# A change to a kernel

A Trainium2 kernel in Tile. Each change is traced through the code before it is run; then its result is given, and at the end why.

## The inputs

From the reference program:

~~~python
D_MODEL = 1024
BATCH = 1
SEQ = 512
DEPTH = 1
HEAD_DIM = 64
A_HEADS = 8
B_HEADS = 8
IDX_HEADS = 8
IDX_DIM = 64
DILATED_PATTERNS = ((128, 1), (512, 4), (2048, 16))
TOPK_MAX = 256
D_A = A_HEADS * HEAD_DIM
D_B = B_HEADS * HEAD_DIM
D_FF = ((8 * D_MODEL + 767) // 768) * 256
ROPE_THETA = 10000.0
RMS_EPS = 1e-6
BLOCK = 128
ATTN_SCALE = HEAD_DIM ** -0.5
IDX_SCALE = (IDX_DIM ** -0.5) * (IDX_HEADS ** -0.5)
IN_SPLITS = (D_A, D_A, D_A, D_B, HEAD_DIM, HEAD_DIM, IDX_HEADS * IDX_DIM, IDX_DIM, IDX_HEADS, D_MODEL, D_MODEL)
IN_OFFSETS = tuple(int(o) for o in np.cumsum(IN_SPLITS)[:-1])
D_IN = int(sum(IN_SPLITS))
kernel_name = 'hybrid_dilated_dsa_gated_block'
_drawn_inputs = setup_inputs
def setup_inputs(seed: int = 0) -> dict:
    key = jax.random.key(seed)
    ks = jax.random.split(key, 12)
    f32 = jnp.float32
    def dense(k, shape, fan_in):
        return jax.random.normal(k, shape, f32) * fan_in ** -0.5
    def gain(k, shape):
        return 1.0 + 0.02 * jax.random.normal(k, shape, f32)
    return {
        'x': jax.random.normal(ks[0], (BATCH, SEQ, D_MODEL), f32),
        'norm_mix': gain(ks[1], (DEPTH, D_MODEL)),
        'w_in': dense(ks[2], (DEPTH, D_MODEL, D_IN), D_MODEL),
        'w_up_a': dense(ks[3], (DEPTH, D_A, D_MODEL), D_A),
        'w_up_b': dense(ks[4], (DEPTH, D_B, D_MODEL), D_B),
        'w_out': dense(ks[5], (DEPTH, D_MODEL, D_MODEL), D_MODEL),
        'norm_ffn': gain(ks[6], (DEPTH, D_MODEL)),
        'w_gate': dense(ks[7], (DEPTH, D_MODEL, D_FF), D_MODEL),
        'w_up': dense(ks[8], (DEPTH, D_MODEL, D_FF), D_MODEL),
        'w_down': dense(ks[9], (DEPTH, D_FF, D_MODEL), D_FF),
        'norm_final': gain(ks[10], (D_MODEL,)),
    }
def setup_inputs(seed=0):
    import zlib
    import numpy as np
    out = dict(_drawn_inputs(seed))
    spreads = {}
    factors = {'norm_mix': 4.492, 'norm_ffn': 3.75, 'norm_final': 2.921}
    for name, (base, spread) in spreads.items():
        noise = np.random.default_rng([zlib.crc32(name.encode()), seed]).standard_normal(out[name].shape)
        drawn = base * np.exp(spread * noise) if base else spread * noise
        out[name] = __import__('jax').numpy.asarray(drawn.astype(out[name].dtype))
    for name, factor in factors.items():
        out[name] = (out[name] * factor).astype(out[name].dtype)
    return out
~~~

## The kernel

This version passes the check below.

~~~python
import math
from contextlib import ExitStack, contextmanager
import numpy as np
import concourse.bass as bass
import concourse.tile as tile
from concourse import mybir
from concourse._compat import with_exitstack
from concourse.masks import make_identity
F32 = mybir.dt.float32
F32R = mybir.dt.float32r
AF = mybir.ActivationFunctionType
ALU = mybir.AluOpType
P = 128
T = 512
D = 1024
KT = D // P
NB = T // P
HD = 64
NH = 8
DFF = 2816
NF = DFF // P
D_IN = 4808
TOPK = 128
EPS = 1e-6
NEG = -1.0e30
LOWEST = -3.0e38
ATTN_SCALE = HD ** -0.5
IDX_SCALE = (64 ** -0.5) * (8 ** -0.5)
QA, KA, VA, QB, KB, VB, QI, KI, WI, GA, GB = (
    0, 512, 1024, 1536, 2048, 2112, 2176, 2688, 2752, 2760, 3784)
@with_exitstack
def hybrid_block(ctx: ExitStack, tc: tile.TileContext, x, norm_mix, w_in, w_up_a, w_up_b, w_out,
                 norm_ffn, w_gate, w_up, w_down, norm_final, c_rope, c_mask, out):
    nc = tc.nc
    x2 = x.rearrange("b t d -> (b t) d")
    out2 = out.rearrange("b t d -> (b t) d")
    win, wua, wub, wo = w_in[0], w_up_a[0], w_up_b[0], w_out[0]
    wg, wu, wd = w_gate[0], w_up[0], w_down[0]
    const = ctx.enter_context(tc.tile_pool(name="const", bufs=1))
    kp = ctx.enter_context(tc.tile_pool(name="kp", bufs=1))
    small = ctx.enter_context(tc.tile_pool(name="small", bufs=4))
    at_stack = ExitStack()
    wp = at_stack.enter_context(tc.tile_pool(name="wp", bufs=1))
    ap = at_stack.enter_context(tc.tile_pool(name="ap", bufs=1))
    levels = {}
    @contextmanager
    def level(n):
        saved = tc.cur_priority
        tc.cur_priority = levels.get(n, 1000000 * n)
        try:
            yield
        finally:
            levels[n] = tc.cur_priority
            tc.cur_priority = saved
    def k2(dt=F32, name="k2"):
        return kp.tile([P, 512], dt, tag="k2", bufs=K2, name=name)
    K2 = 41
    RAW, WB = 5, 8
    RAW2, WB2 = 5, 8
    NFP = 12
    TKL = 4
    VAB = 3
    LOWB = 1
    PRE = 1
    PLO = [(0, 1)]
    PLOA = (1, 0, 1, 1)
    YB = 4
    DOTF = 1.5
    ident = const.tile([P, P], F32, name="ident")
    make_identity(nc, ident)
    warm = const.tile([P, 1], F32, name="warm")
    nc.scalar.activation(warm, ident[:, 0:1], AF.Sqrt)
    xs = []
    tc.cur_priority = 1000000
    def load_x(b):
        halves = []
        for h in range(2):
            t = k2(name=f"x_{b}_{h}")
            nc.sync.dma_start(t, x2[b * P:(b + 1) * P, h * 512:(h + 1) * 512])
            halves.append(t)
        return halves
    WMAX = 512
    cnt = [0]
    def chunk(src, cols, kts=KT, per=2, pool_lo=None):
        res = []
        n = sum(c for _, c in cols)
        sv = src.rearrange("(k p) c -> p k c", p=P)
        for k0 in range(0, kts, per):
            a = min(per, kts - k0)
            raw = wp.tile([P, WMAX], F32, tag="raw", bufs=RAW, name="raw")[:, :a * n].rearrange("p (a c) -> p a c", a=a)
            o = 0
            for c0, cn in cols:
                nc.sync.dma_start(raw[:, :, o:o + cn], sv[:, k0:k0 + a, c0:c0 + cn])
                o += cn
            hi = wp.tile([P, WMAX], F32R, tag="whi", bufs=WB, name="whi")[:, :a * n].rearrange("p (a c) -> p a c", a=a)
            lo = wp.tile([P, WMAX], F32R, tag="wlo", bufs=WB, name="wlo")[:, :a * n].rearrange("p (a c) -> p a c", a=a)
            nc.scalar.activation(hi, raw, AF.Copy)
            cnt[0] += 1
            who = pool_lo or PLO[0]
            eng = nc.gpsimd if who[cnt[0] % len(who)] else nc.vector
            eng.tensor_tensor(lo, raw, hi.bitcast(F32), op=ALU.subtract)
            for j in range(a):
                res.append((hi[:, j], lo[:, j]))
        return res
    def mm3(o, l, r, start, stop):
        nc.tensor.matmul(o, l[0], r[0], start=start, stop=False)
        nc.tensor.matmul(o, l[0], r[1], start=False, stop=False)
        nc.tensor.matmul(o, l[1], r[0], start=False, stop=stop)
    ps_stack = ExitStack()
    ps = ps_stack.enter_context(tc.tile_pool(name="ps", bufs=1, space=bass.MemoryType.PSUM))
    def acc(name="acc"):
        return ps.tile([P, 512], F32, tag="acc", bufs=3, name=name)
    def trp(name="tr"):
        return ps.tile([P, 512], F32, tag="tr", bufs=2, name=name)
    def sps(name="s"):
        return ps.tile([P, 512], F32, tag="s", bufs=3, name=name)
    gs = const.tile([16, P], F32, name="gs")
    nc.sync.dma_start(gs[0:8, :], norm_mix.rearrange("o (k p) -> (o k) p", p=P))
    nc.sync.dma_start(gs[8:16, :], norm_ffn.rearrange("o (k p) -> (o k) p", p=P))
    xs.append(load_x(0))
    W_I1 = chunk(win, [(QI, 256)], pool_lo=(0,))
    for b in range(1, NB):
        xs.append(load_x(b))
    rope = const.tile([P, NB, 2, HD], F32, name="rope")
    nc.sync.dma_start(rope, c_rope)
    gp = trp("gp")
    nc.tensor.transpose(gp[:, :16], gs, ident[:16, :16])
    gT = const.tile([P, 16], F32, name="gT")
    nc.vector.tensor_copy(gT, gp[:, :16])
    def rstd_of(ss, n, name, r=None):
        v = small.tile([P, n], F32, tag="rstd_v", name=f"{name}_v")
        nc.vector.tensor_scalar(v, ss, 1.0 / D, EPS, op0=ALU.mult, op1=ALU.add)
        s = small.tile([P, n], F32, tag="rstd_s", name=f"{name}_s")
        nc.scalar.activation(s, v, AF.Sqrt)
        r = const.tile([P, n], F32, name=f"{name}_r") if r is None else r
        nc.vector.reciprocal(s, s)
        t = small.tile([P, n], F32, tag="rstd_t", name=f"{name}_t")
        for i in range(2):
            if n == 1:
                nc.vector.scalar_tensor_tensor(t, s, v, s, op0=ALU.mult, op1=ALU.mult)
            else:
                nc.vector.tensor_tensor(t, s, s, op=ALU.mult)
                nc.vector.tensor_tensor(t, t, v, op=ALU.mult)
            nc.vector.tensor_scalar(t, t, -0.5, 1.5, op0=ALU.mult, op1=ALU.add)
            nc.vector.tensor_tensor(r if i else s, s, t, op=ALU.mult)
        return r
    def row_bcast(r, name, alloc, pool=None):
        p_ = alloc("rb")
        for b in range(NB):
            nc.tensor.transpose(p_[:, b * P:(b + 1) * P], r[:, b:b + 1].to_broadcast([P, P]), ident)
        t = pool.tile([P, 512], F32, name=name) if pool else k2(name=name)
        nc.vector.tensor_copy(t, p_)
        return t
    hT = [(k2(F32R, f"hTh{k}"), k2(F32R, f"hTl{k}")) for k in range(KT)]
    rs1 = const.tile([P, NB], F32, name="rs1")
    def load_hT(b):
        with level(0):
            turn_x(b)
        ssh = small.tile([P, 2], F32, name="ssh")
        for h in range(2):
            jk = ap.tile([P, 512], F32, tag="sm", bufs=4, name="junk")
            nc.scalar.activation(jk, xs[b][h], AF.Square, accum_out=ssh[:, h:h + 1])
        ss = small.tile([P, 1], F32, name="ss1")
        nc.vector.tensor_tensor(ss, ssh[:, 0:1], ssh[:, 1:2], op=ALU.add)
        rstd_of(ss, 1, f"rs1{b}", rs1[:, b:b + 1])
    def turn_x(b):
        for kk in range(0, KT, 4):
            p_ = (trp if b % 2 else sps)("xT")
            for j in range(4):
                k = kk + j
                nc.tensor.transpose(p_[:, j * P:(j + 1) * P], xs[b][k // 4][:, (k % 4) * P:(k % 4 + 1) * P], ident)
            for j in range(4):
                k = kk + j
                hi, lo = hT[k]
                nc.scalar.activation(hi[:, b * P:(b + 1) * P], p_[:, j * P:(j + 1) * P], AF.Copy, scale=gT[:, k:k + 1])
                nc.vector.scalar_tensor_tensor(lo[:, b * P:(b + 1) * P], p_[:, j * P:(j + 1) * P], gT[:, k:k + 1],
                                               hi[:, b * P:(b + 1) * P].bitcast(F32), op0=ALU.mult, op1=ALU.subtract)
    queue = []
    debt = [0.0]
    def fill(us):
        debt[0] += us
        with level(3):
            while queue and debt[0] > 0:
                cost, part = queue.pop(0)
                part()
                debt[0] -= cost
        if not queue:
            debt[0] = min(debt[0], 0.0)
    def drain(until=0):
        with level(3):
            while len(queue) > until:
                queue.pop(0)[1]()
        debt[0] = 0.0
    def proj_parts(get_w, n, b, done, alloc=None):
        p_ = []
        def part(k0):
            if k0 == 0:
                p_.append(acc("proj"))
            W = get_w()
            for k in range(k0, k0 + 4):
                hi, lo = hT[k]
                mm3(p_[0][:, :n], (hi[:, b * P:(b + 1) * P], lo[:, b * P:(b + 1) * P]), W[k], k == 0, k == KT - 1)
            if k0 + 4 == KT:
                done(p_[0])
        return [(12 * n / 2400, lambda k0=k0: part(k0)) for k0 in (0, 4)]
    def lazily(make):
        got = []
        def get():
            if not got:
                got.append(make())
            return got[0]
        return get
    def rope_to(z, src, nh, b):
        r = rs1[:, b:b + 1]
        s3 = src.rearrange("p (h d) -> p h d", d=HD)
        if nh <= 4:
            t1 = k2(name="t1")
            t1, t2 = t1[:, :nh * HD], t1[:, 256:256 + nh * HD]
        else:
            t1, t2 = k2(name="t1")[:, :nh * HD], k2(name="t2")[:, :nh * HD]
        t13 = t1.rearrange("p (h d) -> p h d", d=HD)
        t23 = t2.rearrange("p (h d) -> p h d", d=HD)
        C = rope[:, b, 0, :].unsqueeze(1).to_broadcast([P, nh, HD])
        Sn = rope[:, b, 1, 0:32].unsqueeze(1).to_broadcast([P, nh, 32])
        Sp = rope[:, b, 1, 32:64].unsqueeze(1).to_broadcast([P, nh, 32])
        nc.vector.scalar_tensor_tensor(t13, s3, r, C, op0=ALU.mult, op1=ALU.mult)
        nc.vector.scalar_tensor_tensor(t23[:, :, 0:32], s3[:, :, 32:64], r, Sn, op0=ALU.mult, op1=ALU.mult)
        nc.vector.scalar_tensor_tensor(t23[:, :, 32:64], s3[:, :, 0:32], r, Sp, op0=ALU.mult, op1=ALU.mult)
        nc.gpsimd.tensor_tensor(z, t1, t2, op=ALU.add)
    HALF = [slice(0, 64), slice(64, 128)]
    def heads_T(zs, slot, name):
        p_ = acc(name)
        for b in range(NB):
            nc.tensor.transpose(p_[:, b * P:(b + 1) * P], zs[b][:, slot * P:(slot + 1) * P], ident)
        return p_
    def queries_T(zs, slot, name):
        p_ = heads_T(zs, slot, name)
        q = [k2(F32R, f"{name}{h}") for h in range(2)]
        for h, (r, o) in enumerate((HALF, HALF[::-1])):
            nc.scalar.activation(q[h][r, :], p_[r, :], AF.Copy)
            nc.vector.tensor_tensor(q[h][o, :], p_[r, :], q[h][r, :].bitcast(F32), op=ALU.subtract)
        return q
    def key_T(zs, slot, name):
        p_ = heads_T(zs, slot, name)
        hi, lo = k2(F32R, name + "h"), k2(F32R, name + "l")
        nc.scalar.activation(hi, p_, AF.Copy)
        nc.vector.tensor_tensor(lo, p_, hi.bitcast(F32), op=ALU.subtract)
        return (hi, hi), lo
    def keys_T(zs, slot, name):
        p_ = heads_T(zs, slot, name)
        hi, lo = [k2(F32R, f"{name}{h}") for h in range(2)], k2(F32R, name + "l")
        for h, r in enumerate(HALF):
            nc.scalar.activation(hi[h][r, :], p_[r, :], AF.Copy)
            nc.scalar.activation(hi[h][HALF[1 - h], :], p_[r, :], AF.Copy)
            nc.vector.tensor_tensor(lo[r, :], p_[r, :], hi[h][r, :].bitcast(F32), op=ALU.subtract)
        return hi, lo
    def mqa_parts(base, get_w1, extra, res, tiles):
        n2 = 328 if extra == "wi" else 384
        zs = lazily(lambda: [k2(name=f"z1_{b}") for b in range(2)] + [k2(name=f"z2_{b}") for b in range(NB)])
        z1 = lambda b: zs()[b // 2][:, (b % 2) * 256:(b % 2 + 1) * 256]
        z2 = lambda b: zs()[2 + b][:, :384]
        get_w2 = lazily(lambda: chunk(win, [(base + 256, n2)], per=1))
        def done1(p_, b):
            rope_to(z1(b), p_[:, :256], 4, b)
        def done2(p_, b):
            rope_to(z2(b)[:, :320], p_[:, :320], 5, b)
            nc.gpsimd.tensor_copy(z2(b)[:, 320:384], z2(b)[:, 256:320])
            if extra == "wi":
                nc.vector.tensor_scalar(tiles[:, b, :], p_[:, 320:328], rs1[:, b:b + 1], IDX_SCALE, op0=ALU.mult, op1=ALU.mult)
            else:
                v = tiles()
                nc.scalar.activation(v[:, b, 0:64], p_[:, 320:384], AF.Copy, scale=rs1[:, b:b + 1])
                nc.vector.scalar_tensor_tensor(v[:, b, 64:128], p_[:, 320:384], rs1[:, b:b + 1],
                                               v[:, b, 0:64].bitcast(F32), op0=ALU.mult, op1=ALU.subtract)
        first = [proj_parts(get_w1, 256, b, lambda p_, b=b: done1(p_, b)) for b in range(NB)]
        second = [proj_parts(get_w2, n2, b, lambda p_, b=b: done2(p_, b)) for b in range(NB)]
        def turn(i, z, slot):
            return [(0.43, lambda: res.__setitem__(i, (queries_T if i else key_T)([z(b) for b in range(NB)], slot, f"mqa{i}")))]
        return (first, second, [turn(1, z1, 0), turn(2, z1, 1)], [turn(0, z2, 2), turn(3, z2, 0), turn(4, z2, 1)])
    va = {}
    def va_parts(c):
        get_w = lazily(lambda: chunk(win, [(VA + 256 * c, 256)]))
        def done(p_, b):
            for pr in (2 * c, 2 * c + 1):
                if b == 0:
                    va[pr] = ap.tile([P, NB, 2, P], F32R, tag="va", bufs=VAB, name=f"va{pr}")
                src = p_[:, pr % 2 * P:(pr % 2 + 1) * P].rearrange("p (s d) -> p s d", s=2)
                vh, vl = va[pr][:, b, :, 0:64], va[pr][:, b, :, 64:128]
                nc.scalar.activation(vh, src, AF.Copy, scale=rs1[:, b:b + 1])
                nc.vector.scalar_tensor_tensor(vl, src, rs1[:, b:b + 1], vh.bitcast(F32), op0=ALU.mult, op1=ALU.subtract)
        return [proj_parts(get_w, 256, b, lambda p_, b=b: done(p_, b)) for b in range(NB)]
    qkA = {}
    def qka_parts(pr):
        get_w = lazily(lambda: chunk(win, [(QA + P * pr, P), (KA + P * pr, P)]))
        zs = lazily(lambda: [k2(name=f"zA{b}") for b in range(2)])
        z = lambda b: zs()[b // 2][:, (b % 2) * 256:(b % 2 + 1) * 256]
        def turn():
            qkA[pr] = [turn([z(b) for b in range(NB)], s, f"qk{s}A{pr}") for s, turn in enumerate((queries_T, keys_T))]
        return ([proj_parts(get_w, 256, b, lambda p_, b=b: rope_to(z(b), p_[:, :256], 4, b)) for b in range(NB)],
                [(0.86, turn)])
    def gate_parts(base, c, store):
        get_w = lazily(lambda: chunk(win, [(base + c * 256, 256)]))
        def part(m, k0, p_):
            if k0 == 0:
                p_.append(acc("gate"))
            W = get_w()
            for k in range(k0, k0 + 2):
                l = (W[k][0][:, m * P:(m + 1) * P], W[k][1][:, m * P:(m + 1) * P])
                mm3(p_[0], l, hT[k], k == 0, k == KT - 1)
            if k0 + 2 == KT:
                t = k2(name="gate")
                nc.vector.tensor_tensor(t, p_[0], rb1[0], op=ALU.mult)
                nc.scalar.activation(t, t, AF.Tanh, scale=0.5)
                store.append(t)
        res = []
        for m in range(2):
            p_ = []
            res.append([(6 * 512 / 2400, lambda m=m, k0=k0, p_=p_: part(m, k0, p_)) for k0 in range(0, KT, 2)])
        return res
    def flat(*lists):
        return [x for l in lists for x in l]
    def qk(o, q, k, half, b, w):
        r = HALF[half]
        qs = slice(b * P, (b + 1) * P)
        return [(o[:, :w], q[half][:, qs], k[0][half][:, :w]), (o[:, :w], q[half][r, qs], k[1][r, :w])]
    def qk_units(units, name):
        tiles = [sps(name) for _ in units]
        mms = [qk(t, q, k, half, b, (b + 1) * P) for t, (q, k, half, b) in zip(tiles, units)]
        for i in range(2):
            for m in mms:
                nc.tensor.matmul(*m[i], start=i == 0, stop=i == 1)
        return tiles
    zero = const.tile([P, P], F32, name="zero")
    nc.gpsimd.memset(zero, 0.0)
    maskb = {0: const.tile([P, P], F32, name="maskb0")}
    nc.gpsimd.affine_select(out=maskb[0], in_=zero, compare_op=ALU.is_ge, fill=NEG, base=0,
                            pattern=[[-1, P]], channel_multiplier=1)
    top, cur = {}, {}
    def topk_rounds(r0, r1):
        for r in range(r0, r1):
            for b in (3, 2, 1):
                w = (b + 1) * P
                src = score[b] if r == 0 else cur[b]
                nc.vector.max(top[b][:, 8 * r:8 * r + 8], src[:, :w])
            if r < TOPK // 8 - 1:
                for b in (3, 2, 1):
                    w = (b + 1) * P
                    src = score[b] if r == 0 else cur[b]
                    nc.vector.match_replace(cur[b][:, :w], top[b][:, 8 * r:8 * r + 8], src[:, :w], LOWEST)
    def topk_mask(b):
        w = (b + 1) * P
        thr = top[b][:, TOPK - 1:TOPK]
        need = small.tile([P, 1], F32, name="need")
        e0 = ap.tile([P, TOPK], F32, tag="e0", bufs=1, name="e0")
        nc.vector.tensor_scalar(e0, top[b], thr, None, op0=ALU.is_equal, op1=ALU.add, accum_out=need)
        eq = ap.tile([P, 512], F32, tag="eq", bufs=1, name="eq")[:, :w]
        nc.vector.tensor_scalar(eq, score[b][:, :w], thr, None, op0=ALU.is_equal)
        cs = cur[b][:, :w]
        nc.vector.tensor_tensor_scan(cs, eq, eq, 0.0, op0=ALU.add, op1=ALU.bypass)
        nc.vector.scalar_tensor_tensor(eq, cs, need, eq, op0=ALU.is_le, op1=ALU.mult)
        nc.vector.scalar_tensor_tensor(eq, score[b][:, :w], thr, eq, op0=ALU.is_gt, op1=ALU.add)
        nc.vector.tensor_scalar(score[b][:, :w], eq, 1.0, -NEG, op0=ALU.subtract, op1=ALU.mult)
        maskb[b] = score[b]
    PTW = 3 * 384 + 512
    def pt_view(t, j0, n, c0, c):
        v = bass.AP(tensor=t.tensor, offset=t.offset + j0 * 384 + c0, ap=[t.ap[0], [384, n], [1, c]])
        return v
    class Head:
        def __init__(self, q, k, half, mask, v, store):
            self.q, self.k, self.half, self.mask, self.v, self.store = q, k, half, mask, v, store
            self.ph = self.pl = None
        def softmax(self, p_, b):
            w = (b + 1) * P
            sm = ap.tile([P, 512], F32, tag="sm", bufs=4, name="sm")[:, :w]
            st = small.tile([P, 3], F32, name="st", bufs=8)
            nc.vector.tensor_tensor_reduce(sm, p_[:, :w], self.mask(b), -ATTN_SCALE, 3.0e38, ALU.add, ALU.min, st[:, 0:1])
            nc.scalar.activation(sm, sm, AF.Exp, bias=st[:, 0:1], scale=-1.0, accum_out=st[:, 1:2])
            nc.vector.reciprocal(st[:, 2:3], st[:, 1:2])
            nc.gpsimd.tensor_scalar(sm, sm, st[:, 2:3], 1.0, op0=ALU.mult, op1=ALU.mult)
            return sm
        def turn(self, sm, b):
            if self.ph is None:
                self.ph = ap.tile([P, PTW], F32R, tag="pth", bufs=2, name="pth")
                self.pl = ap.tile([P, PTW], F32R, tag="ptl", bufs=2, name="ptl")
            t_ = trp("pT")
            for j in range(b + 1):
                nc.tensor.transpose(t_[:, j * P:(j + 1) * P], sm[:, j * P:(j + 1) * P], ident)
            oh = pt_view(self.ph, 0, b + 1, b * P, P)
            ol = pt_view(self.pl, 0, b + 1, b * P, P)
            t3 = t_[:, :(b + 1) * P].rearrange("p (j c) -> p j c", c=P)
            nc.scalar.activation(oh, t3, AF.Copy)
            nc.vector.tensor_tensor(ol, t3, oh.bitcast(F32), op=ALU.subtract)
        def values(self):
            y = sps("y")
            for j in range(NB):
                ph, pl = (t[:, j * 512:j * 384 + 512] for t in (self.ph, self.pl))
                v = self.v(j)
                if j == NB - 1:
                    nc.tensor.matmul(y[0:64, j * P:], v[:, 0:64], pl, start=False, stop=False)
                nc.tensor.matmul(y[:, j * P:], v, ph, start=j == 0, stop=j == NB - 1)
                if j < NB - 1:
                    nc.tensor.matmul(y[0:64, j * P:], v[:, 0:64], pl, start=False, stop=False)
            low = ap.tile([64, 512], F32, tag="low", bufs=LOWB, name="low")
            nc.scalar.activation(low, y[64:128, :], AF.Copy)
            nc.vector.tensor_tensor(self.store(), y[0:64, :], low, op=ALU.add)
    heads = {}
    turning, ready = [], []
    def attn_step(t, make, us):
        units = []
        for half, u in ((0, t), (1, t - 2)):
            if 0 <= u < 32:
                if u % 4 == 0:
                    heads[half] = make(u // 4, half)
                units.append((heads[half], 3 - u % 4))
        with level(2):
            if units:
                tiles = qk_units([(h.q, h.k, h.half, b) for h, b in units], "sc")
            for h in ready:
                h.values()
            ready.clear()
            new = [(h, h.softmax(p_, b), b) for (h, b), p_ in zip(units, tiles)] if units else []
            for h, sm, b in turning:
                h.turn(sm, b)
                if b == 0:
                    ready.append(h)
            turning[:] = new
        fill(us)
    def split(y):
        yh, yl = k2(F32R, "yh"), k2(F32R, "yl")
        nc.scalar.activation(yh, y, AF.Copy)
        nc.vector.tensor_tensor(yl, y, yh.bitcast(F32), op=ALU.subtract)
        return yh, yl
    yA, yB = {}, {}
    mA, mB, mT = [], [], []
    vb = lazily(lambda: ap.tile([P, NB, P], F32R, name="vb"))
    def head_of(pr, half):
        rows = HALF[half]
        def store():
            if half == 0:
                if pr < 4:
                    yA[pr] = kp.tile([P, 512], F32, tag="y", bufs=YB, name=f"A{pr}y")
                else:
                    yB[pr - 4] = ap.tile([P, 512], F32, tag="eq" if pr == 7 else "cur", bufs=1 if pr == 7 else 3, name=f"B{pr}y")
            return (yA[pr] if pr < 4 else yB[pr - 4])[rows, :]
        if pr < 4:
            q, k = qkA[pr]
            return Head(q, k, half, lambda b: lc[:, (3 - b) * P:], lambda j: va[pr][:, j, half], store)
        return Head(bT[pr - 3], bT[0], half, lambda b: maskb[b][:, :(b + 1) * P], lambda j: vb()[:, j], store)
    pe_order = ExitStack()
    pe_order.enter_context(tc.manual_schedule(engines={mybir.EngineType.PE}))
    wis = const.tile([P, NB, 8], F32, name="wis")
    idxT, bT = {}, {}
    first, second, turn1, turn2 = mqa_parts(QI, lambda: W_I1, "wi", idxT, wis)
    V0, (P0, TP0) = va_parts(0), qka_parts(0)
    load_hT(0)
    load_hT(1)
    queue += first[0]
    drain()
    load_hT(2)
    queue += first[1]
    drain()
    load_hT(3)
    queue += flat(first[2], first[3], second[0], turn1[0], second[1], turn1[1], second[2], second[3], V0[0], turn2[0], V0[1], turn2[1], turn2[2])
    drain()
    rb1 = [row_bcast(rs1, "rb1", acc)]
    lc = const.tile([P, 512], F32, name="lc")
    nc.sync.dma_start(lc, c_mask)
    queue += flat(V0[2], V0[3], *P0)
    score = {}
    for b in (3, 2, 1):
        w = (b + 1) * P
        score[b] = sc = ap.tile([P, 512], F32, tag="score", bufs=3, name=f"score{b}")
        for hp in range(4):
            for s, p_ in enumerate(qk_units([(idxT[1 + hp], idxT[0], s, b) for s in range(2)], "dots")):
                h = 2 * hp + s
                rl = ap.tile([P, 512], F32, tag="sm", bufs=4, name="relu")
                nc.scalar.activation(rl[:, :w], p_[:, :w], AF.Relu)
                if h == 0:
                    nc.vector.tensor_scalar(sc[:, :w], rl[:, :w], wis[:, b, h:h + 1], None, op0=ALU.mult)
                else:
                    nc.vector.scalar_tensor_tensor(sc[:, :w], rl[:, :w], wis[:, b, h:h + 1], sc[:, :w], op0=ALU.mult, op1=ALU.add)
            fill(DOTF)
        nc.gpsimd.affine_select(out=sc[:, b * P:w], in_=sc[:, b * P:w], compare_op=ALU.is_ge, fill=LOWEST, base=0,
                                pattern=[[-1, P]], channel_multiplier=1)
    drain()
    for b in (3, 2, 1):
        top[b] = const.tile([P, TOPK], F32, name=f"top{b}")
        cur[b] = ap.tile([P, 512], F32, tag="cur", bufs=3, name=f"cur{b}")
    with level(TKL):
        topk_rounds(0, TOPK // 8)
        for b in (3, 2, 1):
            topk_mask(b)
    PLO[0] = PLOA
    parts = []
    (P1, T1), (P2, T2), (P3, T3) = [qka_parts(pr) for pr in (1, 2, 3)]
    V1 = va_parts(1)
    first, second, turn1, turn2 = mqa_parts(QB, lazily(lambda: chunk(win, [(QB, 256)])), "vb", bT, vb)
    G = [gate_parts(base, c, store) for base, store in ((GA, mA), (GB, mB)) for c in range(4)]
    queue += flat(P1[0], TP0, P1[1], P1[2], P1[3], P2[0], T1, P2[1], P2[2], P2[3], P3[0], T2, P3[1], P3[2], P3[3], V1[0], T3, V1[1], V1[2], V1[3],
                  first[0], first[1], first[2], first[3], second[0], turn1[0], second[1], turn1[1], second[2], second[3], G[0][0], turn2[0], turn2[1], turn2[2], G[0][1])
    for g in G[1:]:
        queue += flat(*g)
    total = len(queue)
    until = {4: total - queue.index(T1[0]) - 1, 8: total - queue.index(T2[0]) - 1, 12: total - queue.index(T3[0]) - 1,
             16: total - queue.index(turn2[2][0]) - 1}
    drain(total - queue.index(P1[PRE][-1]) - 1)
    costs = sum(c for c, _ in queue[:len(queue) - until[16]])
    qa = costs / 16
    qb = sum(c for c, _ in queue[len(queue) - until[16]:]) / 18
    for t in range(36):
        if t in until and len(queue) > until[t]:
            drain(until[t])
        attn_step(t, head_of, qa if t < 16 else qb)
    with level(2):
        for h in ready:
            h.values()
    drain()
    pe_order.close()
    def up_tile(W, y, m, p_):
        for k in range(4):
            l = (W[k][0][:, m * P:(m + 1) * P], W[k][1][:, m * P:(m + 1) * P])
            mm3(p_, l, y[k], k == 0, k == 3)
        return p_
    at_stack.close()
    ps_stack.close()
    tc.cur_priority = 8000000
    ps2 = ctx.enter_context(tc.tile_pool(name="ps2", bufs=8, space=bass.MemoryType.PSUM))
    wp = ctx.enter_context(tc.tile_pool(name="wp2", bufs=1))
    fp = ctx.enter_context(tc.tile_pool(name="fp", bufs=1))
    RAW, WB = RAW2, WB2
    def acc(name="o"):
        return ps2.tile([P, 512], F32, tag="o", bufs=7, name=name)
    def acc8(name):
        return ps2.tile([P, 512], F32, tag="o8", bufs=1, name=name)
    PLO[0] = (0, 1)
    x1 = [load_x(b) for b in range(NB)]
    yA = [split(yA[i]) for i in range(4)]
    for c in range(4):
        U = chunk(wua, [(c * 256, 256)], kts=4)
        for j in range(2):
            t = mA[2 * c + j]
            u_ = up_tile(U, yA, j, acc("up"))
            nc.vector.scalar_tensor_tensor(t, t, 1.0, u_, op0=ALU.add, op1=ALU.mult)
    yB = [split(yB[i]) for i in range(4)]
    for c in range(4):
        U = chunk(wub, [(c * 256, 256)], kts=4)
        for j in range(2):
            m = 2 * c + j
            t, t2 = mA[m], mB[m]
            u_ = up_tile(U, yB, j, acc("up"))
            nc.vector.scalar_tensor_tensor(t2, t2, 1.0, u_, op0=ALU.add, op1=ALU.mult)
            nc.vector.tensor_tensor(t, t, t2, op=ALU.add)
            hi, lo = k2(F32R, f"mh{m}"), k2(F32R, f"ml{m}")
            nc.scalar.activation(hi, t, AF.Copy)
            nc.vector.tensor_tensor(lo, t, hi.bitcast(F32), op=ALU.subtract)
            mT.append((hi, lo))
    ssh2 = const.tile([P, NB, 2], F32, name="ssh2")
    h2 = []
    for h in range(2):
        W = chunk(wo, [(512 * h, 512)], per=1)
        po = [acc("x1") for b in range(NB)]
        for k in range(KT):
            for b in range(NB):
                mm3(po[b], (mT[k][0][:, b * P:(b + 1) * P], mT[k][1][:, b * P:(b + 1) * P]), W[k], k == 0, k == KT - 1)
        for b in range(NB):
            nc.vector.scalar_tensor_tensor(x1[b][h], po[b], 0.5, x1[b][h], op0=ALU.mult, op1=ALU.add)
        for k in range(4 * h, 4 * h + 4):
            t_ = acc("x1T")
            for b in range(NB):
                nc.tensor.transpose(t_[:, b * P:(b + 1) * P], x1[b][h][:, (k % 4) * P:(k % 4 + 1) * P], ident)
            hi, lo = k2(F32R, f"h2h{k}"), k2(F32R, f"h2l{k}")
            nc.scalar.activation(hi, t_, AF.Copy, scale=gT[:, 8 + k:9 + k])
            nc.vector.scalar_tensor_tensor(lo, t_, gT[:, 8 + k:9 + k], hi.bitcast(F32), op0=ALU.mult, op1=ALU.subtract)
            h2.append((hi, lo))
        for b in range(NB):
            jk = k2(name="junk")
            nc.scalar.activation(jk, x1[b][h], AF.Square, accum_out=ssh2[:, b, h:h + 1])
    ss2 = const.tile([P, NB], F32, name="ss2")
    nc.vector.tensor_tensor(ss2, ssh2[:, :, 0], ssh2[:, :, 1], op=ALU.add)
    rs2 = rstd_of(ss2, NB, "rs2")
    rb2 = row_bcast(rs2, "rb2", acc8, fp)
    gF = fp.tile([P, D], F32, name="gF")
    actT = []
    for f in range(0, NF, 2):
        G = []
        W = chunk(wg, [(f * P, 256)])
        for j in range(2):
            p_ = acc("g")
            for k in range(KT):
                mm3(p_, (W[k][0][:, j * P:(j + 1) * P], W[k][1][:, j * P:(j + 1) * P]), h2[k], k == 0, k == KT - 1)
            g = fp.tile([P, 512], F32, tag="g", bufs=3, name="g")
            nc.vector.tensor_tensor(g, p_, rb2, op=ALU.mult)
            nc.scalar.activation(g, g, AF.Silu)
            G.append(g)
        W = chunk(wu, [(f * P, 256)])
        for j in range(2):
            p_ = acc("u")
            for k in range(KT):
                mm3(p_, (W[k][0][:, j * P:(j + 1) * P], W[k][1][:, j * P:(j + 1) * P]), h2[k], k == 0, k == KT - 1)
            u = fp.tile([P, 512], F32, tag="u", bufs=2, name="u")
            nc.vector.tensor_tensor(u, p_, rb2, op=ALU.mult)
            nc.vector.tensor_tensor(u, u, G[j], op=ALU.mult)
            if f < NFP:
                hi, lo = fp.tile([P, 512], F32R, name=f"ah{f + j}"), fp.tile([P, 512], F32R, name=f"al{f + j}")
            else:
                hi, lo = [(kp.tile([P, 512], F32R, tag="y", bufs=YB, name=f"a{n}{f + j}") if f + j >= NF - 4 else k2(F32R, f"a{n}{f + j}")) for n in "hl"]
            nc.scalar.activation(hi, u, AF.Copy)
            nc.vector.tensor_tensor(lo, u, hi.bitcast(F32), op=ALU.subtract)
            actT.append((hi, lo))
    nc.sync.dma_start(gF, bass.AP(tensor=norm_final.tensor, offset=norm_final.offset, ap=[[0, P], [1, D]]))
    po = {(b, h): (acc8 if (b, h) == (0, 0) else acc)(f"o{b}{h}") for b in range(NB) for h in range(2)}
    LAST = 4
    W = {}
    for f in range(NF):
        for h in range(2):
            W[f, h] = chunk(wd[f * P:(f + 1) * P], [(512 * h, 512)], kts=1, per=1)[0]
        if f < NF - LAST:
            for b in range(NB):
                for h in range(2):
                    mm3(po[b, h], (actT[f][0][:, b * P:(b + 1) * P], actT[f][1][:, b * P:(b + 1) * P]), W[f, h], f == 0, False)
    for b in range(NB):
        ss = small.tile([P, 2], F32, name="ss3")
        for h in range(2):
            for f in range(NF - LAST, NF):
                mm3(po[b, h], (actT[f][0][:, b * P:(b + 1) * P], actT[f][1][:, b * P:(b + 1) * P]), W[f, h], False, f == NF - 1)
            o = x1[b][h]
            nc.vector.tensor_tensor(o, po[b, h], o, op=ALU.add)
            jk = fp.tile([P, 512], F32, tag="g", bufs=3, name="jk")
            nc.scalar.activation(jk, o, AF.Square, accum_out=ss[:, h:h + 1])
            nc.gpsimd.tensor_tensor(o, o, gF[:, h * 512:(h + 1) * 512], op=ALU.mult)
        ss3 = small.tile([P, 1], F32, name="ss3s")
        nc.vector.tensor_tensor(ss3, ss[:, 0:1], ss[:, 1:2], op=ALU.add)
        rs3 = rstd_of(ss3, 1, f"rs3_{b}")
        nc.vector.tensor_scalar(x1[b][0], x1[b][0], rs3, None, op0=ALU.mult)
        nc.sync.dma_start(out2[b * P:(b + 1) * P, 0:512], x1[b][0])
        nc.scalar.activation(x1[b][1], x1[b][1], AF.Copy, scale=rs3)
        nc.sync.dma_start(out2[b * P:(b + 1) * P, 512:1024], x1[b][1])
def _constants():
    half = HD // 2
    inv = (10000.0 ** (-np.arange(half) / half)).astype(np.float32)
    ang = np.arange(T, dtype=np.float32)[:, None] * inv[None, :]
    c, s = np.cos(ang.astype(np.float64)), np.sin(ang.astype(np.float64))
    tab = np.stack([np.concatenate([c, c], 1), np.concatenate([-s, s], 1)], 1).astype(np.float32)
    tab = np.ascontiguousarray(tab.reshape(NB, P, 2, HD).transpose(1, 0, 2, 3))
    d = 384 + np.arange(P)[:, None] - np.arange(512)[None, :]
    n = (d <= 128).astype(int) + (d % 4 == 0) + (d % 16 == 0)
    n[d < 0] = 0
    mask = np.where(n > 0, np.log(np.maximum(n, 1)) / ATTN_SCALE, NEG).astype(np.float32)
    return tab, mask
_INS = ['x', 'norm_mix', 'w_in', 'w_up_a', 'w_up_b', 'w_out', 'norm_ffn', 'w_gate', 'w_up', 'w_down', 'norm_final']
_OUTS = [((1, 512, 1024), 'float32')]
def kernel(**inputs):
    import concourse.bacc as _bacc
    from concourse.bass_utils import run_bass_kernel_spmd as _run
    nc = _bacc.Bacc("TRN2", target_bir_lowering=False, num_devices=1)
    arrays, args = {}, []
    c_rope, c_mask = _constants()
    given = {name: np.ascontiguousarray(inputs[name]) for name in _INS}
    given.update(c_rope=c_rope, c_mask=c_mask)
    for name, a in given.items():
        arrays[f"in_{name}"] = a
        args.append(nc.dram_tensor(f"in_{name}", a.shape, mybir.dt.from_np(a.dtype), kind="ExternalInput").ap())
    for i, (shape, dtype) in enumerate(_OUTS):
        args.append(nc.dram_tensor(f"out_{i}", shape, mybir.dt.from_np(np.dtype(dtype)), kind="ExternalOutput").ap())
    with tile.TileContext(nc) as tc:
        hybrid_block(tc, *args)
    r = _run(nc, [arrays], core_ids=[0])
    return r.results[0]["out_0"]
~~~

## The check

Each version is built for the chip and then run in the instruction-level simulator with its race detector on. The run must end, and the outputs must be finite and agree with the reference within bounds. A version can fail by a data race, a semaphore race, a deadlock, NaN or inf, wrong values, a read of memory that it has not written, or a refusal by the build. The simulator fills memory that was never written with NaN and refuses most reads of bytes that still belong to an earlier tile. Tile gives a tile its slot at its first write; tiles of one tag take their slots in the order in which the code first writes them, while other ready work may be reordered; a deadlock over slots is found when the kernel is built.

## Change 1, to the kernel above

~~~diff
--- before.py
+++ after.py
@@ -30,7 +30,7 @@
     0, 512, 1024, 1536, 2048, 2112, 2176, 2688, 2752, 2760, 3784)
 @with_exitstack
 def hybrid_block(ctx: ExitStack, tc: tile.TileContext, x, norm_mix, w_in, w_up_a, w_up_b, w_out,
-                 norm_ffn, w_gate, w_up, w_down, norm_final, c_rope, c_mask, out):
+                 norm_ffn, w_gate, w_up, w_down, norm_final, c_rope, c_ropeT, c_mask, out):
     nc = tc.nc
     x2 = x.rearrange("b t d -> (b t) d")
     out2 = out.rearrange("b t d -> (b t) d")
@@ -61,7 +61,8 @@
     TKL = 4
     VAB = 3
     LOWB = 1
-    PRE = 1
+    PRE = 3
+    RT1, RT2, RT3 = 1, 0, 0
     PLO = [(0, 1)]
     PLOA = (1, 0, 1, 1)
     YB = 4
@@ -121,8 +122,10 @@
     W_I1 = chunk(win, [(QI, 256)], pool_lo=(0,))
     for b in range(1, NB):
         xs.append(load_x(b))
-    rope = const.tile([P, NB, 2, HD], F32, name="rope")
+    rope = k2(name="rope").rearrange("p (b s d) -> p b s d", b=NB, s=2)
     nc.sync.dma_start(rope, c_rope)
+    ropeT = ap.tile([P, 2, 512], F32, name="ropeT")
+    nc.sync.dma_start(ropeT, c_ropeT)
     gp = trp("gp")
     nc.tensor.transpose(gp[:, :16], gs, ident[:16, :16])
     gT = const.tile([P, 16], F32, name="gT")
@@ -228,55 +231,104 @@
         nc.vector.scalar_tensor_tensor(t23[:, :, 32:64], s3[:, :, 0:32], r, Sp, op0=ALU.mult, op1=ALU.mult)
         nc.gpsimd.tensor_tensor(z, t1, t2, op=ALU.add)
     HALF = [slice(0, 64), slice(64, 128)]
+    HALF = [slice(0, 64), slice(64, 128)]
+    def queries(z, name):
+        q = [k2(F32R, f"{name}{h}") for h in range(2)]
+        for h, (r, o) in enumerate((HALF, HALF[::-1])):
+            nc.scalar.activation(q[h][r, :], z[r, :], AF.Copy)
+            nc.vector.tensor_tensor(q[h][o, :], z[r, :], q[h][r, :].bitcast(F32), op=ALU.subtract)
+        return q
+    def key_pair(z, name):
+        hi, lo = k2(F32R, name + "h"), k2(F32R, name + "l")
+        nc.scalar.activation(hi, z, AF.Copy)
+        nc.vector.tensor_tensor(lo, z, hi.bitcast(F32), op=ALU.subtract)
+        return (hi, hi), lo
+    def keys(z, name, heads=(0, 1)):
+        hi, lo = [None, None], k2(F32R, name + "l")
+        for h in heads:
+            r = HALF[h]
+            hi[h] = k2(F32R, f"{name}{h}")
+            nc.scalar.activation(hi[h][r, :], z[r, :], AF.Copy)
+            nc.scalar.activation(hi[h][HALF[1 - h], :], z[r, :], AF.Copy)
+            nc.vector.tensor_tensor(lo[r, :], z[r, :], hi[h][r, :].bitcast(F32), op=ALU.subtract)
+        return hi, lo
     def heads_T(zs, slot, name):
         p_ = acc(name)
         for b in range(NB):
             nc.tensor.transpose(p_[:, b * P:(b + 1) * P], zs[b][:, slot * P:(slot + 1) * P], ident)
         return p_
-    def queries_T(zs, slot, name):
-        p_ = heads_T(zs, slot, name)
-        q = [k2(F32R, f"{name}{h}") for h in range(2)]
-        for h, (r, o) in enumerate((HALF, HALF[::-1])):
-            nc.scalar.activation(q[h][r, :], p_[r, :], AF.Copy)
-            nc.vector.tensor_tensor(q[h][o, :], p_[r, :], q[h][r, :].bitcast(F32), op=ALU.subtract)
-        return q
-    def key_T(zs, slot, name):
-        p_ = heads_T(zs, slot, name)
-        hi, lo = k2(F32R, name + "h"), k2(F32R, name + "l")
-        nc.scalar.activation(hi, p_, AF.Copy)
-        nc.vector.tensor_tensor(lo, p_, hi.bitcast(F32), op=ALU.subtract)
-        return (hi, hi), lo
-    def keys_T(zs, slot, name):
-        p_ = heads_T(zs, slot, name)
-        hi, lo = [k2(F32R, f"{name}{h}") for h in range(2)], k2(F32R, name + "l")
-        for h, r in enumerate(HALF):
-            nc.scalar.activation(hi[h][r, :], p_[r, :], AF.Copy)
-            nc.scalar.activation(hi[h][HALF[1 - h], :], p_[r, :], AF.Copy)
-            nc.vector.tensor_tensor(lo[r, :], p_[r, :], hi[h][r, :].bitcast(F32), op=ALU.subtract)
-        return hi, lo
-    def mqa_parts(base, get_w1, extra, res, tiles):
-        n2 = 328 if extra == "wi" else 384
+    def slot_parts(get_w, m, done):
+        p_ = []
+        def part(k0):
+            if k0 == 0:
+                p_.append(acc("slot"))
+            W = get_w()
+            for k in range(k0, k0 + 2):
+                mm3(p_[0], (W[k][0][:, m * P:(m + 1) * P], W[k][1][:, m * P:(m + 1) * P]), hT[k], k == 0, k == KT - 1)
+            if k0 + 2 == KT:
+                done(p_[0])
+        return [(6 * 512 / 2400, lambda k0=k0: part(k0)) for k0 in range(0, KT, 2)]
+    def rope_T(p_):
+        raw, sw, z = k2(name="raw"), k2(name="sw"), k2(name="z")
+        nc.scalar.activation(raw, p_, AF.Copy)
+        for i in range(4):
+            o = i ^ 1
+            nc.scalar.dma_start(sw[32 * i:32 * i + 32, :], raw[32 * o:32 * o + 32, :])
+        (nc.vector if RT1 else nc.gpsimd).tensor_tensor(z, raw, ropeT[:, 0, :], op=ALU.mult)
+        (nc.vector if RT2 else nc.gpsimd).tensor_tensor(sw, sw, ropeT[:, 1, :], op=ALU.mult)
+        (nc.vector if RT3 else nc.gpsimd).tensor_tensor(z, z, sw, op=ALU.add)
+        return z
+    def idx_parts(get_w1, res, tiles):
         zs = lazily(lambda: [k2(name=f"z1_{b}") for b in range(2)] + [k2(name=f"z2_{b}") for b in range(NB)])
         z1 = lambda b: zs()[b // 2][:, (b % 2) * 256:(b % 2 + 1) * 256]
         z2 = lambda b: zs()[2 + b][:, :384]
-        get_w2 = lazily(lambda: chunk(win, [(base + 256, n2)], per=1))
+        get_w2 = lazily(lambda: chunk(win, [(QI + 256, 328)], per=1))
         def done1(p_, b):
             rope_to(z1(b), p_[:, :256], 4, b)
         def done2(p_, b):
             rope_to(z2(b)[:, :320], p_[:, :320], 5, b)
             nc.gpsimd.tensor_copy(z2(b)[:, 320:384], z2(b)[:, 256:320])
-            if extra == "wi":
-                nc.vector.tensor_scalar(tiles[:, b, :], p_[:, 320:328], rs1[:, b:b + 1], IDX_SCALE, op0=ALU.mult, op1=ALU.mult)
-            else:
-                v = tiles()
-                nc.scalar.activation(v[:, b, 0:64], p_[:, 320:384], AF.Copy, scale=rs1[:, b:b + 1])
-                nc.vector.scalar_tensor_tensor(v[:, b, 64:128], p_[:, 320:384], rs1[:, b:b + 1],
+            nc.vector.tensor_scalar(tiles[:, b, :], p_[:, 320:328], rs1[:, b:b + 1], IDX_SCALE, op0=ALU.mult, op1=ALU.mult)
+        first = [proj_parts(get_w1, 256, b, lambda p_, b=b: done1(p_, b)) for b in range(NB)]
+        second = [proj_parts(get_w2, 328, b, lambda p_, b=b: done2(p_, b)) for b in range(NB)]
+        def turn(i, z, slot):
+            return [(0.43, lambda: res.__setitem__(i, (queries if i else key_pair)(heads_T([z(b) for b in range(NB)], slot, f"idx{i}"), f"idx{i}")))]
+        return (first, second, [turn(1, z1, 0), turn(2, z1, 1)], [turn(0, z2, 2), turn(3, z2, 0), turn(4, z2, 1)])
+    def mqa_parts(res):
+        ws = [lazily(lambda c=c: chunk(win, [(QB + 256 * c, 256)])) for c in range(2)] + [lazily(lambda: chunk(win, [(KB, 128)], per=4))]
+        def done_q(i, p_):
+            res[1 + i] = queries(rope_T(p_), f"qB{i}")
+        def done_kv(p_):
+            z = k2(name="kv")
+            nc.scalar.activation(z, p_, AF.Copy)
+            sw = k2(name="sw")
+            for i in range(2):
+                nc.scalar.dma_start(sw[32 * i:32 * i + 32, :], z[32 - 32 * i:64 - 32 * i, :])
+            kz = k2(name="z")
+            r = HALF[0]
+            nc.vector.tensor_tensor(kz[r, :], z[r, :], ropeT[r, 0, :], op=ALU.mult)
+            nc.vector.tensor_tensor(sw[r, :], sw[r, :], ropeT[r, 1, :], op=ALU.mult)
+            nc.vector.tensor_tensor(kz[r, :], kz[r, :], sw[r, :], op=ALU.add)
+            hi, lo = k2(F32R, "kBh"), k2(F32R, "kBl")
+            for o in HALF:
+                nc.scalar.activation(hi[o, :], kz[r, :], AF.Copy)
+            for o in HALF:
+                nc.vector.tensor_tensor(lo[o, :], kz[r, :], hi[r, :].bitcast(F32), op=ALU.subtract)
+            res[0] = (hi, hi), lo
+            kv.append(z)
+        def turn_v():
+            t_ = acc("vT")
+            for b in range(NB):
+                nc.tensor.transpose(t_[:, b * HD:(b + 1) * HD], kv[0][HALF[1], b * P:(b + 1) * P], ident[HALF[1], HALF[1]])
+            v = vb()
+            for b in range(NB):
+                src = t_[:, b * HD:(b + 1) * HD]
+                nc.scalar.activation(v[:, b, 0:64], src, AF.Copy, scale=rs1[:, b:b + 1])
+                nc.vector.scalar_tensor_tensor(v[:, b, 64:128], src, rs1[:, b:b + 1],
                                                v[:, b, 0:64].bitcast(F32), op0=ALU.mult, op1=ALU.subtract)
-        first = [proj_parts(get_w1, 256, b, lambda p_, b=b: done1(p_, b)) for b in range(NB)]
-        second = [proj_parts(get_w2, n2, b, lambda p_, b=b: done2(p_, b)) for b in range(NB)]
-        def turn(i, z, slot):
-            return [(0.43, lambda: res.__setitem__(i, (queries_T if i else key_T)([z(b) for b in range(NB)], slot, f"mqa{i}")))]
-        return (first, second, [turn(1, z1, 0), turn(2, z1, 1)], [turn(0, z2, 2), turn(3, z2, 0), turn(4, z2, 1)])
+        kv = []
+        return ([slot_parts(ws[2], 0, done_kv)] +
+                [slot_parts(ws[i // 2], i % 2, lambda p_, i=i: done_q(i, p_)) for i in range(4)], [(0.43, turn_v)])
     va = {}
     def va_parts(c):
         get_w = lazily(lambda: chunk(win, [(VA + 256 * c, 256)]))
@@ -292,12 +344,10 @@
     qkA = {}
     def qka_parts(pr):
         get_w = lazily(lambda: chunk(win, [(QA + P * pr, P), (KA + P * pr, P)]))
-        zs = lazily(lambda: [k2(name=f"zA{b}") for b in range(2)])
-        z = lambda b: zs()[b // 2][:, (b % 2) * 256:(b % 2 + 1) * 256]
-        def turn():
-            qkA[pr] = [turn([z(b) for b in range(NB)], s, f"qk{s}A{pr}") for s, turn in enumerate((queries_T, keys_T))]
-        return ([proj_parts(get_w, 256, b, lambda p_, b=b: rope_to(z(b), p_[:, :256], 4, b)) for b in range(NB)],
-                [(0.86, turn)])
+        qkA[pr] = {}
+        def done(m, p_):
+            qkA[pr][m] = (keys if m else queries)(rope_T(p_), f"qk{m}A{pr}")
+        return [slot_parts(get_w, m, lambda p_, m=m: done(m, p_)) for m in range(2)]
     def gate_parts(base, c, store):
         get_w = lazily(lambda: chunk(win, [(base + c * 256, 256)]))
         def part(m, k0, p_):
@@ -443,15 +493,15 @@
                     yB[pr - 4] = ap.tile([P, 512], F32, tag="eq" if pr == 7 else "cur", bufs=1 if pr == 7 else 3, name=f"B{pr}y")
             return (yA[pr] if pr < 4 else yB[pr - 4])[rows, :]
         if pr < 4:
-            q, k = qkA[pr]
+            q, k = qkA[pr][0], qkA[pr][1]
             return Head(q, k, half, lambda b: lc[:, (3 - b) * P:], lambda j: va[pr][:, j, half], store)
         return Head(bT[pr - 3], bT[0], half, lambda b: maskb[b][:, :(b + 1) * P], lambda j: vb()[:, j], store)
     pe_order = ExitStack()
     pe_order.enter_context(tc.manual_schedule(engines={mybir.EngineType.PE}))
     wis = const.tile([P, NB, 8], F32, name="wis")
     idxT, bT = {}, {}
-    first, second, turn1, turn2 = mqa_parts(QI, lambda: W_I1, "wi", idxT, wis)
-    V0, (P0, TP0) = va_parts(0), qka_parts(0)
+    first, second, turn1, turn2 = idx_parts(lambda: W_I1, idxT, wis)
+    V0, P0 = va_parts(0), qka_parts(0)
     load_hT(0)
     load_hT(1)
     queue += first[0]
@@ -463,7 +513,9 @@
     queue += flat(first[2], first[3], second[0], turn1[0], second[1], turn1[1], second[2], second[3], V0[0], turn2[0], V0[1], turn2[1], turn2[2])
     drain()
     rb1 = [row_bcast(rs1, "rb1", acc)]
-    lc = const.tile([P, 512], F32, name="lc")
+    for i in range(2):
+        nc.gpsimd.tensor_tensor(ropeT[:, i, :], ropeT[:, i, :], rb1[0], op=ALU.mult)
+    lc = ap.tile([P, 512], F32, name="lc")
     nc.sync.dma_start(lc, c_mask)
     queue += flat(V0[2], V0[3], *P0)
     score = {}
@@ -491,19 +543,17 @@
         for b in (3, 2, 1):
             topk_mask(b)
     PLO[0] = PLOA
-    parts = []
-    (P1, T1), (P2, T2), (P3, T3) = [qka_parts(pr) for pr in (1, 2, 3)]
+    P1, P2, P3 = [qka_parts(pr) for pr in (1, 2, 3)]
     V1 = va_parts(1)
-    first, second, turn1, turn2 = mqa_parts(QB, lazily(lambda: chunk(win, [(QB, 256)])), "vb", bT, vb)
+    B, TV = mqa_parts(bT)
     G = [gate_parts(base, c, store) for base, store in ((GA, mA), (GB, mB)) for c in range(4)]
-    queue += flat(P1[0], TP0, P1[1], P1[2], P1[3], P2[0], T1, P2[1], P2[2], P2[3], P3[0], T2, P3[1], P3[2], P3[3], V1[0], T3, V1[1], V1[2], V1[3],
-                  first[0], first[1], first[2], first[3], second[0], turn1[0], second[1], turn1[1], second[2], second[3], G[0][0], turn2[0], turn2[1], turn2[2], G[0][1])
-    for g in G[1:]:
+    queue += flat(*P1, *P2, *V1, *P3, *B, TV)
+    for g in G:
         queue += flat(*g)
     total = len(queue)
-    until = {4: total - queue.index(T1[0]) - 1, 8: total - queue.index(T2[0]) - 1, 12: total - queue.index(T3[0]) - 1,
-             16: total - queue.index(turn2[2][0]) - 1}
-    drain(total - queue.index(P1[PRE][-1]) - 1)
+    until = {t: total - queue.index(part) - 1 for t, part in ((3, P1[1][-1]), (7, V1[3][-1]), (11, P3[1][-1]), (15, TV[0]))}
+    until[16] = until[15]
+    drain(total - queue.index(P1[0][PRE]) - 1)
     costs = sum(c for c, _ in queue[:len(queue) - until[16]])
     qa = costs / 16
     qb = sum(c for c, _ in queue[len(queue) - until[16]:]) / 18
@@ -641,12 +691,13 @@
     ang = np.arange(T, dtype=np.float32)[:, None] * inv[None, :]
     c, s = np.cos(ang.astype(np.float64)), np.sin(ang.astype(np.float64))
     tab = np.stack([np.concatenate([c, c], 1), np.concatenate([-s, s], 1)], 1).astype(np.float32)
+    tabT = np.ascontiguousarray(np.tile(tab.transpose(2, 1, 0), (2, 1, 1)))
     tab = np.ascontiguousarray(tab.reshape(NB, P, 2, HD).transpose(1, 0, 2, 3))
     d = 384 + np.arange(P)[:, None] - np.arange(512)[None, :]
     n = (d <= 128).astype(int) + (d % 4 == 0) + (d % 16 == 0)
     n[d < 0] = 0
     mask = np.where(n > 0, np.log(np.maximum(n, 1)) / ATTN_SCALE, NEG).astype(np.float32)
-    return tab, mask
+    return tab, tabT, mask
 _INS = ['x', 'norm_mix', 'w_in', 'w_up_a', 'w_up_b', 'w_out', 'norm_ffn', 'w_gate', 'w_up', 'w_down', 'norm_final']
 _OUTS = [((1, 512, 1024), 'float32')]
 def kernel(**inputs):
@@ -654,9 +705,9 @@
     from concourse.bass_utils import run_bass_kernel_spmd as _run
     nc = _bacc.Bacc("TRN2", target_bir_lowering=False, num_devices=1)
     arrays, args = {}, []
-    c_rope, c_mask = _constants()
+    c_rope, c_ropeT, c_mask = _constants()
     given = {name: np.ascontiguousarray(inputs[name]) for name in _INS}
-    given.update(c_rope=c_rope, c_mask=c_mask)
+    given.update(c_rope=c_rope, c_ropeT=c_ropeT, c_mask=c_mask)
     for name, a in given.items():
         arrays[f"in_{name}"] = a
         args.append(nc.dram_tensor(f"in_{name}", a.shape, mybir.dt.from_np(a.dtype), kind="ExternalInput").ap())
~~~

### Trace

**Step 1. The hunks in order.**
- Signature: adds `c_ropeT`.
- Knobs: `PRE = 3`, `RT1, RT2, RT3`. `VAB = 3` and `K2 = 41` are untouched.
- `rope` moves from `const` to tag `k2`. New `ropeT` [P,2,512] in `ap`, loaded by DMA.
- `queries`, `key_pair`, `keys` now take a tile `z`. New `slot_parts` (tag `acc`) and `rope_T` (three `k2` tiles and four DMAs).
- `idx_parts` keeps the old indexer path. `mqa_parts` is new: `kv`, `turn_v` through `acc`, `vb`.
- `qka_parts`: two slots of 4 parts. `qkA[pr]` is a dict.
- `head_of` and the P0 unpacking are adapted.
- `ropeT` is multiplied by `rb1`. `lc` moves to `ap`.
- Queue order is now `*P1, *P2, *V1, *P3, *B, TV`, then the gates. `until` has keys 3, 7, 11, 15, 16.
- `_constants` and `kernel` add `tabT`.

**Step 2. Space in phase 1, in bytes.**
- `const`: without `rope` and `lc`, about 4064.
- `kp`: 41·2048 + 4·2048 = 92160.
- `small`: about 1280.
- `wp`: 10240 + 32768 = 43008.
- `ap`: sm 8192, va 12288, score 6144, cur 6144, e0 512, eq 2048, pth/ptl 26624, low 2048, vb 2048, ropeT 4096, lc 2048, which is 72192.

The total is 212704. The Trainium skill's SBUF page gives 224 − 16, about 208 KiB, or about 212,800. This leaves about 100 bytes, tight but under.

**Step 3. Rope arithmetic.** `tabT` is [64,2,512] tiled to [128,2,512], so partition d of each head holds cos, and −sin or sin. `sw` exchanges 32-row blocks through `o = i ^ 1`: rows 0–31 receive rows 32–63, matching `-s` on the first half. The row scale enters once, by `ropeT[:, i, :] * rb1[0]`, and `rope_T` applies none. The first read of `ropeT` in P0 comes after that multiply in code, so Tile orders it. The indexer still uses `rope` and `rs1`. The values agree.

**Step 4. Operands.** In `lo[o, :], kz[r, :], hi[r, :]` both SBUF inputs start at partition 0; only the output moves, so the quadrant hang condition is not met. In `queries`, `z[r]` and `q[h][r]` share a start. GpSimd in `rope_T` touches only SBUF, because `raw` is copied by ScalarE first. `turn_v` transposes `kv[0][64:128, ...]` with `ident[64:128, 64:128]`: both operands sit at partition 64 and the output is [128,64]. `chunk(..., per=4)` with n = 128 fills 512 columns, equal to `WMAX`. These are legal.

**Step 5. Are the 41 `k2` slots enough?** At the indexer: hT 16, rope 1, zs 6, idx 10, plus rotating temporaries, after the x tiles go: 33. In attention around t = 9: hT 16, rb1 1, three pairs 15, temporaries 4, making 36. Around t = 13: 17 + 10 + kv 1 + keys 2 + queries 4–6 + temporaries, at most about 40. In the gates, queries are released as the 16 gate tiles accumulate, near 37. The temporaries' own release needs no later PE work. This tag does not block.

**Step 6. The moved V1 and the `va` tag.** `va` has `bufs=VAB`, 3. V0 writes va[0] and va[1]. In `va_parts(1)`, `done` at b = 0 loops `for pr in (2, 3)`: va[2] takes the third slot, and va[3] needs the slot of va[0]. Which instruction last reads va[0]?

Pair 0, half 1 uses `u = t - 2`, so u = 0..3 falls at t = 2..5. Its b = 0 unit is scored at t = 5 and goes into `turning`. At t = 6 `h.turn(sm, b)` runs and `ready.append(h)` follows. At t = 7, `for h in ready: h.values()` issues the matmuls reading `va[0][:, j, 1]`. Thus va[0] is free only after matmuls issued in `attn_step(7)`.

**Step 7. Where V1 stands in PE order.** The block is under `tc.manual_schedule(engines={mybir.EngineType.PE})`, so PE work keeps code order. `until` contains `(7, V1[3][-1])`, and `drain(until[7])` stands before `attn_step(7)`. Every V1 part is therefore issued earlier than the values of pair 0, half 1, whatever the fill costs. By those costs:
- work left to TV is 5.12 + 10.24 + 10.24 + 10.24 + 25.6 + 0.43 = 61.9
- `qa` = 3.87
- V1[0] ends at 17.9, in the fill of t = 4
- V1[3] begins at 23.04, in the fill of t = 5, and ends in that of t = 6.

Even the scores of step 7 come after it.

**Step 8. Does PE actually stop, or can it pass V1 with va[3] pending?** Each V1[b] takes one `acc` tile, and `acc` has `bufs=3`. The V1[0] tile is read by the copies into va[2] and also by `vh` and `vl` for va[3]. The latter have no slot, so this PSUM tile is not released. V1[1] and V1[2] take the other two, and their reads into va[3] wait likewise. V1[3] at k0 = 0 calls `acc("proj")`, the fourth tile, and its first matmul needs the V1[0] bank back.

The chain closes:
- the matmul of V1[3] waits for the V1[0] accumulator
- that waits for the writes of va[3]
- those wait for va[0]'s slot
- that waits for `values()` of step 7
- `values()` stands behind V1[3] on PE.

Reordering on ScalarE or VectorE breaks no link, since PE order is fixed and `va` slots are granted in code order.

**Step 9. Was the order different before?** In the old queue V1[0] stood after P3[0], T2 and the rest of P3. Drain 8 reached only T2, and drain 12 included V1[0] before T3. The va[3] write then came after step 7's values unless fills ran far ahead. The move ahead of P3, with a forced drain at 7, is what inverts it.

**Step 10. Remaining places.** `until[16] = until[15]` and `queue.index` on distinct tuples resolve. `vb()` is written in TV, drained by t = 15, before its use. Phase 2 drops about 4 KiB of `const`. Nothing further is found.

**Step 11. Weighing.** The cycle over `va` and `acc` follows from printed constants and holds on every schedule respecting PE code order; slot deadlocks are found at build. The one competitor is the space margin of about 100 bytes, which appears to fit. The forecast is a deadlock reported at V1[3] in the fill before attention step 7.

Verdict before the run: it deadlocks (chance of passing: 4 in 100).

### Result

The version deadlocked.

~~~text
DeadlockException: Deadlock detected!
Tile va3_1639 (needed by I-1640, InstActivation from kernel.py::341) is waiting for a slot of tag 'va' of pool 'ap' (bufs=3); all of that tag's slots are held by va0_714, va1_717, va2_1636.
Tile whi_2037 (needed by I-2039, InstActivation from kernel.py::98) is waiting for a slot of tag 'whi' (without tag= or offset=, a tile's tag is its name) of pool 'wp' (bufs=8); all of that tag's slots are held by whi_1562, whi_1568, whi_1574, whi_1580, whi_1806, whi_1813, whi_1820, whi_1827.
Tile raw_2133 (needed by I-2134, InstDMACopy from kernel.py::94) is waiting for a slot of tag 'raw' (without tag= or offset=, a tile's tag is its name) of pool 'wp' (bufs=5); all of that tag's slots are held by raw_2035, raw_2041, raw_2115, raw_2121, raw_2127.
Tile proj_1745 (needed by I-1746, InstMatmult from kernel.py::107) is waiting for a slot of tag 'acc' of pool 'ps' (bufs=3); all of that tag's slots are held by proj_1559, proj_1642, proj_1716.
If the tiles on a line above must be live at the same time, raise bufs= for their tag or give some of them another tag.
  line 716, in kernel: with tile.TileContext(nc) as tc:
~~~

## Trying a fix

Step 8 found this cycle: va3_1639 waits behind va0_714, va1_717 and va2_1636, while proj_1745 is V1[3]'s accumulator, behind those of V1[0] to V1[2]. V1 must follow step 7's values; a fourth `va` slot costs 4096 bytes, against about 100 spare.

~~~diff
--- before.py
+++ after.py
@@ -548,9 +548,9 @@
     B, TV = mqa_parts(bT)
     G = [gate_parts(base, c, store) for base, store in ((GA, mA), (GB, mB)) for c in range(4)]
-    queue += flat(*P1, *P2, *V1, *P3, *B, TV)
+    queue += flat(*P1, *P2, *P3, B[0], *V1, *B[1:], TV)
     for g in G:
         queue += flat(*g)
     total = len(queue)
-    until = {t: total - queue.index(part) - 1 for t, part in ((3, P1[1][-1]), (7, V1[3][-1]), (11, P3[1][-1]), (15, TV[0]))}
+    until = {t: total - queue.index(part) - 1 for t, part in ((3, P1[1][-1]), (7, P2[1][-1]), (11, P3[1][-1]), (12, V1[3][-1]), (15, TV[0]))}
     until[16] = until[15]
     drain(total - queue.index(P1[0][PRE]) - 1)
~~~

Work before V1 is 30.72; fills reach 27.07 after t = 6 and 30.93 after t = 7, so V1 starts behind step 7's values. The drain at 12 precedes va[2]'s first use at 13. Earlier P3 and B[0] raise `k2` to about 37 of 41: 17 fixed, 15 for three pairs, 5 for B[0]. The margin of about 100 bytes and a fault hidden behind this deadlock remain the risks; passing is likely. Chance of passing: 77 in 100.

The patched version passed the check.

The pass confirms the cure, not the estimate of about 37 `k2` slots; the patched version was not run on a chip. "V1 must follow step 7's values" is too strong: with three accumulators, only V1[3] had to. B[0] ahead of V1 thus adds margin, and by the costs the drain at 12 finds V1 already issued. The change's order of V1 before P3 and its key of 7 for V1[3] are given up.

## Why change 1 failed

A slot passes on only after its last reader, so under a fixed PE order that reader may not stand behind PE work that waits for the slot, directly or through an accumulator. That a slot is taken at the first write comes from the section on the check, that `va0` still held its slot from the message; the order comes from the code. The older passing kernel had the same three `va` slots and three accumulators; its V1[3] was issued in the fill of t = 8, after the values of step 7.

On a chip. The build stops while the instructions are being ordered, so no program exists and nothing reaches a chip.

The trace in hindsight. The forecast was right, by the real cause: steps 6 to 8 decided it.

Step 9 is false: "The va[3] write then came after step 7's values unless fills ran far ahead". In the old queue V1[0] ended at 29.88 of cost at about 4.46 per fill, thus in the fill of t = 6, before those values in code order. What saved it was V1[3], starting at 35.86, in the fill of t = 8. So the step's last sentence is wrong too: the move inverts the order of V1[3] and those values, not that of the va[3] write.

The space sum of step 2 recounts to 212704. The patched version, which differs only in queue order and the drain keys, passed, which settles the doubts over space and `k2` slots for that version.

To carry over. When work is moved under a fixed PE order, find the PE instruction that last frees each slot it needs, and check that nothing ahead of that instruction on PE waits for the slot, directly or because the moved work holds all the accumulators.
